# A change to a kernel

A Trainium2 kernel in raw Bass. Each change is traced through the code before it is run; then its result is given, and at the end why.

## The inputs

From the reference program:

~~~python
D_MODEL = 1024
BATCH = 1
SEQ = 256
DEPTH = 2
N_MEM = 256
MIX_HALF = D_MODEL // 2
A_HEADS = 4
A_HEAD_DIM = MIX_HALF // A_HEADS
DILATED_GROUPS = ((128, 1), (512, 4), (2048, 16))
PAD_MULTIPLE = 2048
RG_WIDTH = MIX_HALF
RG_BLOCKS = 4
RG_BLOCK_DIM = RG_WIDTH // RG_BLOCKS
RG_C = 8.0
CONV_WIDTH = 4
POOL_WINDOWS = (2, 4, 8, 16)
POOL_GROUP_DIM = D_MODEL // len(POOL_WINDOWS)
XA_HEADS = 4
XA_HEAD_DIM = D_MODEL // XA_HEADS
D_FF = 4 * D_MODEL
IN_COLS = 3 * MIX_HALF + 2 * RG_WIDTH
N_EVEN = (DEPTH + 1) // 2
N_ODD = DEPTH // 2
EPS = 1e-6
MEM_LEN = 256
HEAD_DIM = 64
N_CONV_GROUPS = 6
CONV_CH = N_CONV_GROUPS * HEAD_DIM
CONV_WIDTH_2 = 31
N_Q_HEADS = 6
N_KV_HEADS = 2
SWA_Q = N_Q_HEADS * HEAD_DIM
SWA_KV = N_KV_HEADS * HEAD_DIM
WINDOW = 128
BLOCK = 128
N_MEM_HEADS = 4
MEM_W = N_MEM_HEADS * HEAD_DIM
D_MIX = CONV_CH + SWA_Q + MEM_W
D_IN = 2 * CONV_CH + SWA_Q + 2 * SWA_KV + MEM_W
D_FF_2 = 2816
ROPE_THETA = 10000.0
_drawn_inputs = setup_inputs
def setup_inputs(seed=0):
    out = dict(first_inputs(seed))
    for name, value in second_inputs(seed + 1).items():
        if name != "x":
            out[name + "_2"] = value
    return out
def setup_inputs(seed=0):
    import zlib
    import numpy as np
    out = dict(_drawn_inputs(seed))
    spreads = {}
    factors = {'mem_norm_g': 8.0,
     'mix_norm_g': 4.711,
     'xattn_norm_g': 8.0,
     'ev_q_norm_g': 8.0,
     'ev_k_norm_g': 8.0,
     'ev_gate_a_b': 8.0,
     'ev_gate_x_b': 8.0,
     'xa_q_norm_g': 8.0,
     'xa_k_norm_g': 8.0,
     'ffn1_norm_2': 5.941,
     'mix_norm_2': 5.474,
     'conv_b_2': 3.491,
     'conv_ln_g_2': 18.051,
     'conv_ln_b_2': 21.975,
     'swa_q_norm_2': 8.0,
     'swa_k_norm_2': 8.0,
     'swa_sinks_2': 32.4,
     'mem_norm_2': 8.0,
     'mem_q_norm_2': 8.0,
     'mem_k_norm_2': 8.0,
     'ffn2_norm_2': 6.538}
    for name, (base, spread) in spreads.items():
        noise = np.random.default_rng([zlib.crc32(name.encode()), seed]).standard_normal(out[name].shape)
        drawn = base * np.exp(spread * noise) if base else spread * noise
        out[name] = __import__('jax').numpy.asarray(drawn.astype(out[name].dtype))
    for name, factor in factors.items():
        out[name] = (out[name] * factor).astype(out[name].dtype)
    return out
~~~

## The kernel

This version passes the check below. Parts that the changes do not touch are left out, as marked.

~~~python
from contextlib import ExitStack
import concourse.bass as bass
from concourse import mybir
import numpy as np
F32, F32R, BF16, I32 = mybir.dt.float32, mybir.dt.float32r, mybir.dt.bfloat16, mybir.dt.int32
ACT, ALU, AX = mybir.ActivationFunctionType, mybir.AluOpType, mybir.AxisListType
P = 128
S, D = 256, 1024
NT, KC = S // P, D // P
EPS = 1e-6
UNIT = 2048
SLOTS = 3
# ... lines 13 to 17 left out
    at, out = 0, {}
# ... lines 19 to 50 left out
    def mark(self, name, *key, n=1):
        signal = "vector_step" if name in VECTOR_STEPS else name
        sem = self.sem(signal)
        self.counts[signal] += n
        assert (name, key) not in self.values, (name, key)
        self.values[name, key] = self.counts[signal]
        return sem, n
    def landed(self, name, *key):
        return self.mark(name, *key, n=16)
    def at(self, name, *key):
        signal = "vector_step" if name in VECTOR_STEPS else name
        return self.sem(signal), self.known[name, key] if self.known else 1
class Buffers:
    def __init__(self, nc, ctx):
# ... lines 65 to 70 left out
        self.xT = sb("xT", [P, KC, 2, S], F32R)
# ... lines 72 to 104 left out
    def pair(self, bank):
        return self.ps[:, bank, :].rearrange("p (k n) -> p k n", k=2)
# ... lines 107 to 137 left out
    def k_rows(self, pair):
        return self.arena[:, 10 + pair, :].rearrange("p (t n) -> p t n", t=NT)
# ... lines 140 to 148 left out
L_FFA, L_CONV, L_QK, L_MQ, L_MK, L_MV, L_WO, L_FFB = 0, 33, 36, 38, 40, 41, 42, 46
# ... lines 150 to 159 left out
SWA, MEM = range(0, 6), range(6, 10)
class Window:
# ... lines 162 to 174 left out
    def scores(self, b, pair, t):
        n = P * self.tiles(pair, t)
        return b.ps[:, 2 * (pair % 2) + t, 0:2 * n].rearrange("p (s n) -> p s n", s=2)
    def tiles(self, pair, t):
        return t + 1 if pair < 3 else NT
    def column(self, pair, mm, t):
        return P * (2 * mm + t) - (P if pair < 3 and mm else 0)
    def width(self, pair):
        return 3 * P if pair < 3 else 4 * P
def window_rows(b, heads):
    if heads == SWA:
        at, dst = b.ps[:, 6:8, 0:390], b.arena[:, 9, 0:768]
    else:
        at, dst = b.ps[:, 4:6, 0:260], b.arena[:, 10, 512:1024]
# ... lines 189 to 194 left out
def tensor_program(nc, b, M):
    pe, ps, at, mark = nc.tensor, b.ps, M.at, M.mark
    ident = b.c("ident")
    def tile(out, u, j, src, k, first, last):
        s, cs = u % SLOTS, slice(j * P, j * P + P)
        pe.matmul(out, b.w_hi[:, s, cs], src[:, k, 0, :], start=first, stop=False)
        pe.matmul(out, b.w_lo[:, s, cs], src[:, k, 0, :], start=False, stop=False)
        return pe.matmul(out, b.w_hi[:, s, cs], src[:, k, 1, :], start=False, stop=last)
    def wide_tile(bank, u, j, src, k, first, last):
        s, cs = u % SLOTS, slice(j * P, j * P + P)
        hi, lo = b.w_hi[:, s, cs], b.w_lo[:, s, cs]
        if first:
            pe.matmul(ps[:, bank, :].rearrange("p (a n) -> p a n", a=2), hi, src[:, k, :, :], start=True, stop=False)
            return pe.matmul(ps[:, bank, 0:S], lo, src[:, k, 0, :], start=False, stop=last)
        pe.matmul(ps[:, bank, 0:S], lo, src[:, k, 0, :], start=False, stop=False)
        return pe.matmul(ps[:, bank, :].rearrange("p (a n) -> p a n", a=2), hi, src[:, k, :, :], start=False, stop=last)
    def up_unit(u, bank, of=None):
        pe.wait_ge(*at("lo", u))
        if of is None:
            for h in range(2):
                for k in range(KC):
                    last = wide_tile(bank + h, u, 2 * k + h, b.xT, k, k == 0, k == KC - 1)
        else:
            for k in range(KC):
                pe.wait_ge(*at("xlo", of, k))
                for h in range(2):
                    last = wide_tile(bank + h, u, 2 * k + h, b.xT, k, k == 0, k == KC - 1)
        last.then_inc(*mark("unit", u))
    def head_unit(u, bank, of=None):
        pe.wait_ge(*at("lo", u))
        out = b.pair(bank)
        for k in range(KC):
            if of is not None:
                pe.wait_ge(*at("xlo", of, k))
            for h in range(2):
                last = tile(out[:, h, :], u, 2 * k + h, b.xT, k, k == 0 and h == 0, k == KC - 1 and h == 1)
        last.then_inc(*mark("unit", u))
    def rows_part(u, out, t, src, ks, pitch, off, first, last_k):
        s, ts, n = u % SLOTS, slice(t * P, t * P + P), out.shape[-1]
        for j, k in enumerate(ks):
            cs = slice(off + j * pitch, off + j * pitch + n)
            h, l = src[:, k, 0, ts], src[:, k, 1, ts]
            pe.matmul(out, h, b.w_hi[:, s, cs], start=(first and j == 0), stop=False)
            pe.matmul(out, h, b.w_lo[:, s, cs], start=False, stop=False)
            last = pe.matmul(out, l, b.w_hi[:, s, cs], start=False, stop=(last_k and j == len(ks) - 1))
        return last
    def rows_units(u0, banks, src, halves, n, per_unit):
        for i, k in enumerate(range(0, KC, per_unit)):
            u, ks = u0 + i, list(range(k, k + per_unit))
            pe.wait_ge(*at("lo", u))
            for t in range(NT):
                for h in range(halves):
                    last = rows_part(u, ps[:, banks[t][h], 0:n], t, src, ks, halves * n, h * n, k == 0, k + per_unit == KC)
                if t == 0 and k + per_unit == KC:
                    last.then_inc(*mark("tile0", u))
            last.then_inc(*mark("unit", u))
    def value_unit(u, bank):
        pe.wait_ge(*at("lo", u))
# ... lines 253 to 273 stand in the diff
                    if bk < 3:
                        last.then_inc(*mark("xo", f, bk))
            last.then_inc(*mark("unit", u))
    def column_sums(name, src, bank, at_col=0):
        for t in range(NT):
            last = pe.matmul(ps[:, bank, at_col + t:at_col + t + 1], src[:, t * P:t * P + P], b.c("ones")[:, 0:1],
                             start=True, stop=True)
        last.then_inc(*mark("csum", name))
    def stream_sums(f, bank):
        pe.wait_ge(*(at("sqsum_x0") if f == "x0" else at("sqsum", f, KC - 1)))
        column_sums(f, b.acc(), bank)
    def memory_sums(tag, bank):
        pe.wait_ge(*at("sqsum_m", tag))
        column_sums(tag, b.acc_m(), bank)
    def spread(f, bank):
        pe.wait_ge(*at("diag", f))
        n = 2 if f == "ffn1_1" else 1
        pe.matmul(ps[:, bank, 0:n * S], b.c("ones"), b.ff[:, 2:2 + n, :].rearrange("p a n -> p (a n)"), start=True,
                  stop=True).then_inc(*mark("spread", f))
    def chunk_transposes(bank, rows, n):
        for j in range(n):
            last = pe.transpose(ps[:, bank, j * P:j * P + P], rows[:, j * P:(j + 1) * P], ident)
        return last
    def key_columns(l, pair, banks):
        tag = f"xk{l}{pair}"
        for t in range(NT):
            pe.wait_ge(*at("hrow", tag, t))
            chunk_transposes(banks[t], b.k_rows(pair)[:, t, :], 4).then_inc(*mark("ctr", tag, t))
    def scores(tag, i, hd, bank):
        masked = hd.get("neg") is not None
        if masked:
            pe.matmul(ps[:, bank, :], b.ident_b[:, :], hd["neg"], start=True, stop=False)
        for t in range(NT):
            for j, (q, k) in enumerate(zip(hd["q"], hd["k"])):
                last = pe.matmul(ps[:, bank, HALVES[t]], q[:, t * P:t * P + P], k, start=(j == 0 and not masked),
                                 stop=(j == len(hd["q"]) - 1 and (t == 1 or not masked)))
        last.then_inc(*mark("sc", tag, i))
    def turned(tag, i, bank):
        pb = b.pb(tag)[:, (i % 2) * 512:(i % 2) * 512 + 512].rearrange("p (t n) -> p t n", t=NT)
        pe.wait_ge(*at("pn", tag, i))
        for t in range(NT):
            for mm in range(NT):
                last = pe.transpose(ps[:, bank, mm * S + t * P:mm * S + t * P + P], pb[:, t, mm * P:mm * P + P], ident)
        last.then_inc(*mark("pt", tag, i))
    def product(tag, i, hd, bank):
        ptb = b.ptb(tag)[:, (i % 2) * 512:(i % 2) * 512 + 512]
        pe.wait_ge(*at("ptc", tag, i))
        for cc, (p0, p1, off) in enumerate(hd["place"]):
            for mm in range(NT):
                last = pe.matmul(ps[p0:p1, bank, off:off + S], hd["v"](mm, cc), ptb[:, mm * S:mm * S + S],
                                 start=(mm == 0), stop=(mm == NT - 1))
        last.then_inc(*mark("pv", tag, i))
    def feed_forward(f, u, gated, after_first, after_second, in_down=None):
        n = FF2_UPS if gated else FF1_UPS
# ... lines 328 to 349 left out
        for oc in range(KC):
# ... lines 351 to 353 left out
            for kc in range(per_out):
# ... lines 355 to 363 left out
                elif kc == per_out - 1:
# ... lines 365 to 369 left out
    def start_unit(u, bank):
        for k in range(KC):
# ... lines 372 to 374 left out
            for h in range(2):
                last = wide_tile(bank + h, u, 2 * k + h, b.xT, k, k == 0, k == KC - 1)
# ... lines 377 to 383 left out
    spread("x0", 4)
# ... lines 385 to 389 left out
    rows_units(U_QK, ((4, 5), (6, 7)), b.xT, 2, 512, 2)
    pe.wait_ge(*at("conv", 3))
# ... lines 392 to 400 left out
    rows_units(U_V, ((0,), (1,)), b.xT, 1, 512, 4)
# ... lines 402 to 409 left out
    def keys_pair(l, pair, banks):
        rows_units(U_KEYS[l][pair], ((banks[0],), (banks[1],)), b.memT, 1, 512, 4)
# ... lines 412 to 433 left out
        last = rows_part(u, ps[:, 6 + t, :], t, b.memT, [0, 1, 2, 3], 512, 0, True, False)
# ... lines 435 to 439 left out
        last = rows_part(u + 1, ps[:, 6 + t, :], t, b.memT, [4, 5, 6, 7], 512, 0, False, True)
# ... lines 441 to 450 left out
    def even_chunk(k):
        pe.wait_ge(*(at("ylo") if k < 4 else at("olo", "at0", 1 if k < 6 else 3)))
    out_projection(U_WO, "xat0", ((4, 5), (0, 1), (2, 3), (6, 7)), even_chunk)
# ... lines 454 to 457 left out
    def cross(l, f, out):
# ... lines 459 to 493 left out
        def chunk(k):
# ... lines 495 to 502 left out
            pe.wait_ge(*at("olo", tag, h))
        out_projection(U_O[l], out, ((0, 1), (2, 3), (4, 5), (6, 7)), chunk)
# ... lines 505 to 507 left out
    def spread_in_6(f):
        return lambda: spread(f, 6)
    feed_forward("mlp0", U_FF[0], False, sums_in_6("mlp0"), spread_in_6("mlp0"))
    pe.wait_ge(*at("lo", U_POOL))
    for g in range(4):
        for j in range(2):
            pe.wait_ge(*at("xlo", "mix1", 2 * g + j))
        for t in range(NT):
            s, ts, out = U_POOL % SLOTS, slice(t * P, t * P + P), ps[:, 2 * t + g // 2, HALVES[g % 2]]
            for j in range(2):
                h, l = b.xT[:, 2 * g + j, 0, ts], b.xT[:, 2 * g + j, 1, ts]
# ... lines 519 to 531 left out
        last = pe.matmul(ps[:, bank, off + P:off + S], b.slot2(6)[:, 1, kc * P:kc * P + P], am[:, 1, g, P:S],
                         start=False, stop=True)
# ... lines 534 to 550 left out
    for l in range(2):
        u0 = U_LAYER + PER_LAYER * l
        fa, mx, fb = f"ffn1_{l}", f"mix_{l}", f"ffn2_{l}"
# ... lines 554 to 567 left out
        spread(mx, 4)
        head_unit(u0 + L_CONV + 2, 2)
        rows_units(u0 + L_QK, ((5,), (6,)), b.xT, 1, 512, 4)
        pe.wait_ge(*at("factor", mx))
        rows_units(u0 + L_MQ, ((7,), (4,)), b.xT, 1, 384, 4)
# ... lines 573 to 580 left out
        pe.wait_ge(*at("scaled", f"conv{l}", 2))
# ... lines 582 to 605 left out
        def window_product(i):
            group, v = (SWA, W.v) if i < 3 else (MEM, W.mv)
# ... lines 608 to 628 left out
                pe.matmul(ps[:, 4, 0:S], b.tap_diagonal(j), yp[:, 2, j:j + S], start=(j == 0),
                          stop=(j == 30)).then_inc(*mark("tapmm", l, j))
        pe.wait_ge(*at("qkcol", l, 1))
        window_scores(0)
        window_scores(1)
        memory_tile(u0 + L_MV, 1, 6)
        third_channel(5)
        def memory_columns(name, rows):
            pe.wait_ge(*at("hrow", f"{name}{l}", 1))
            for t in range(NT):
                for j in range(2):
                    last = pe.transpose(ps[:, 5, (2 * t + j) * P:(2 * t + j + 1) * P], rows[:, t, j * P:(j + 1) * P], ident)
            last.then_inc(*mark("ctr", f"{name}{l}"))
        memory_columns("mk", W.mk_rows)
        def rows_turned(group):
            rows = window_rows(b, group)[1]
            pe.wait_ge(*at("orow", l, group.start))
            for k in range(len(group) // 2):
                bank = 2 if group == MEM else (6, 6, 7)[k]
                for t in range(NT):
                    last = pe.transpose(ps[:, bank, (k % 2) * S + t * P:(k % 2) * S + t * P + P], rows[:, t, k * P:k * P + P],
                                        ident)
            last.then_inc(*mark("otr", l, group.start))
        for i in range(5):
            window_turned(i)
            if i == 0:
                pe.wait_ge(*at("mkcol", l))
                memory_columns("mq", qr[:, :, 512:768])
                pe.wait_ge(*at("vcopy", tag, 1))
                pe.wait_ge(*at("mvcopy", l))
                pe.wait_ge(*at("hrow", f"mq{l}", 0))
            third_channel(5)
            if i == 3:
                pe.wait_ge(*at("third", l))
                pe.wait_ge(*at("mqcol", l))
            window_product(i)
            if i + 2 < 5:
                if i == 1:
                    pe.wait_ge(*at("mqcol", l))
                window_scores(i + 2)
            third_channel(4)
            if i == 3:
                rows_turned(SWA)
        def conv_sums():
            pe.wait_ge(*at("third", l))
            pe.wait_ge(*at("taps", l))
            for k in range(3):
                last = pe.matmul(ps[:, 3, 0:S], b.c("ones"), yc[:, k, :], start=(k == 0), stop=(k == 2))
            last.then_inc(*mark("chsum", l))
        def conv_variance():
            pe.wait_ge(*at("csq", l))
            for t in range(NT):
                for k in range(3):
                    last = pe.matmul(ps[:, 1, t:t + 1], lt[:, k, t * P:t * P + P], b.c("ones")[:, 0:1], start=(k == 0),
# ... lines 683 to 703 stand in the diff
def down_ends(gated):
    per_out = 2 * (FF2_UPS if gated else FF1_UPS)
    ends = {((i + 1) * per_out - 1) // 16: i for i in range(KC)}
    return [ends.get(d) for d in range(per_out // 2)]
def out_ready(M, f, u, gated, i):
    per_out = 2 * (FF2_UPS if gated else FF1_UPS)
    tiles = (i + 1) * per_out
    first = u + (2 * FF2_UPS if gated else FF1_UPS)
    return M.at("oc", f, i) if tiles % 16 else M.at("unit", first + tiles // 16 - 1)
def scalar_program(nc, b, M, d):
    act, ps, at, mark, landed = nc.scalar, b.ps, M.at, M.mark, M.landed
    done_units = [0]
    def highs(upto):
        while done_units[0] <= min(upto, N_UNITS - 1):
            u = done_units[0]
            s, w = u % SLOTS, width(u)
            act.wait_ge(*at("d_w%d" % s, u))
            if u >= SLOTS:
                act.wait_ge(*at("unit", u - SLOTS))
            act.activation(b.w_hi[:, s, 0:w], b.raw[:, s, 0:w], ACT.Copy).then_inc(*mark("hi", u))
            done_units[0] += 1
    def gain_of(f):
        return b.g1("g_joined") if f == "ffn1_1" else b.gain(f)
    def x_high(f, c):
        act.activation(b.xT[:, c, 0, :], b.x[:, c, :], ACT.Copy, scale=gain_of(f)[:, c:c + 1]).then_inc(*mark("xhi", f, c))
    def x_chunk(f, c):
        act.wait_ge(*at("xadd", f, c))
        if f == "out":
            if c >= 4:
                act.wait_ge(*at("sqsum", f, max(c - 4, 1)))
            act.activation(b.sq(c), b.x[:, c, :], ACT.Square).then_inc(*mark("sq", f, c))
            act.activation(b.tmp[:, c // 2, HALVES[c % 2]], b.x[:, c, :], ACT.Copy,
                           scale=b.gain("final_1")[:, c:c + 1]).then_inc(*mark("xg", c))
            return
        x_high(f, c)
        if f == "ffn1_1":
            if c >= 2:
                act.wait_ge(*at("sqsum", f, c - 2))
                act.wait_ge(*at("sqsum_j", c - 2))
            act.activation(b.ff[:, 2 + c % 2, :], b.x[:, c, :], ACT.Square).then_inc(*mark("sq", f, c))
            act.activation(b.ff[:, 4 + c % 2, :], b.x[:, c, :], ACT.Square,
                           scale=b.gain("final_0")[:, c:c + 1]).then_inc(*mark("sq_j", c))
            return
        if c >= 4:
            act.wait_ge(*at("sqsum", f, max(c - 4, 1)))
        act.activation(b.sq(c), b.x[:, c, :], ACT.Square).then_inc(*mark("sq", f, c))
    def x_pair(f, bk):
        act.wait_ge(*at("xadd", f, 2 * bk + 1))
        for c in (2 * bk, 2 * bk + 1):
            x_high(f, c)
        if bk >= 2:
            act.wait_ge(*at("sqsum", f, 2 * bk - 3))
        act.activation(b.sq_pair(bk), b.x[:, 2 * bk:2 * bk + 2, :], ACT.Square).then_inc(*mark("sq", f, 2 * bk + 1))
    def factor(f, bank):
        act.wait_ge(*at("spread", f))
        if f == "ffn1_1":
            act.activation(b.ff[:, 1, :], ps[:, bank, S:2 * S], ACT.Copy).then_inc(*mark("factor_j"))
        act.activation(b.factor(), ps[:, bank, 0:S], ACT.Copy).then_inc(*mark("factor", f))
    def second_half(u, tmp, bank, name, j, free=None):
# ... lines 763 to 765 left out
        act.activation(tmp, ps[:, bank:bank + 2, S:2 * S], ACT.Copy).then_inc(*mark("half", name, j))
# ... lines 767 to 787 left out
    def turned(tag, i, bank):
# ... lines 789 to 791 left out
        act.activation(b.ptb(tag)[:, (i % 2) * 512:(i % 2) * 512 + 512], ps[:, bank, :],
                       ACT.Copy).then_inc(*mark("ptc", tag, i))
    def head_high(tag, i, ks, bank, free):
        n = ks.stop - ks.start
        act.wait_ge(*at("unit", free))
        act.wait_ge(*at("pv", tag, i))
        act.activation(b.xT[:, ks, 0, :], ps[:, bank, 0:n * S].rearrange("p (k n) -> p k n", k=n),
                       ACT.Copy).then_inc(*mark("ohi", tag, i))
    def key_copies(tag, dst8, banks, pair):
        for t in range(NT):
            act.wait_ge(*at("ctr", tag, t))
            act.activation(dst8[:, 4 * pair:4 * pair + 4, t * P:t * P + P],
                           ps[:, banks[t], :].rearrange("p (k n) -> p k n", k=4), ACT.Copy).then_inc(*mark("kcol", tag, t))
    def value_copy(l, h, bank):
        act.wait_ge(*at("unit", U_VALUES[l][h]))
        act.wait_ge(*at("root", "mem1"))
        for t in range(NT):
            c = act.activation(b.vx()[:, t, 256 * h:256 * h + 256], ps[:, bank, HALVES[t]], ACT.Copy,
                               scale=b.stat[:, RM][:, t:t + 1])
        c.then_inc(*mark("vxcopy", l, h))
    def memory_high(tag, src, c):
        act.activation(b.memT[:, c, 0, :], src[:, c, :], ACT.Copy, scale=b.gain(tag)[:, c:c + 1]).then_inc(*mark("mhi", tag, c))
    def feed_forward(f, u, gated, nxt, spare=None):
        n = FF2_UPS if gated else FF1_UPS
        for j in range(n):
            if gated:
# ... lines 818 to 829 left out
                act.activation(b.hT[:, 2 * j:2 * j + 2, 0, :], b.hid(6), ACT.Copy).then_inc(*mark("hhi", f, j))
            else:
# ... lines 832 to 836 left out
                act.activation(b.hT[:, 2 * j:2 * j + 2, 0, :], b.hid(4 + j % 2), ACT.Copy).then_inc(*mark("hhi", f, j))
        for dn, oc in enumerate(down_ends(gated)):
            v = u + (2 * n if gated else n) + dn
            if oc is not None:
# ... lines 841 to 843 left out
                act.activation(b.ff[:, 0, :], ps[:, 4 + oc % 4, S:2 * S], ACT.Copy).then_inc(*mark("ohalf", f, oc))
# ... lines 845 to 859 left out
    for half in range(2):
# ... lines 861 to 865 left out
        act.activation(b.w_hi[:, 0, cs], b.raw[:, 0, cs], ACT.Copy).then_inc(*mark("hi_half", half))
# ... lines 867 to 917 left out
    for t in range(NT):
        act.activation(b.arena[:, 7, t * 512:t * 512 + 512], ps[:, t, :], ACT.Copy,
# ... lines 920 to 922 left out
    for t in range(NT):
        act.wait_ge(*at("ctr", "k", t))
        act.activation(b.quad(4)[:, :, t * P:t * P + P], ps[:, 6 + t, :].rearrange("p (k n) -> p k n", k=4),
                       ACT.Copy).then_inc(*mark("kcol", "k", t))
# ... lines 927 to 929 left out
    def key_squares(l, pair, banks):
        u = U_KEYS[l][pair]
        if pair:
            act.wait_ge(*at("hms", f"xk{l}0", 1))
        head_squares(f"xk{l}{pair}", [ps[:, banks[t], :] for t in range(NT)], [b.half(15, t) for t in range(NT)],
# ... lines 935 to 954 left out
    act.activation(b.xT[:, 0:4, 0, :], b.quad(8), ACT.Copy).then_inc(*mark("yhi"))
# ... lines 956 to 963 left out
    for bk in range(4):
        x_pair("xat0", bk)
    highs(U_WO + 6)
    def cross(l, out):
# ... lines 968 to 1003 left out
        for bk in range(4):
            x_pair(out, bk)
# ... lines 1006 to 1018 left out
    for t in range(NT):
        act.activation(b.slot2(6)[:, t, :].rearrange("p (a n) -> p a n", a=2), ps[:, 2 * t:2 * t + 2, :], ACT.Copy,
# ... lines 1021 to 1024 left out
    for bk in range(4):
        x_pair("xat1", bk)
# ... lines 1027 to 1057 left out
    for l in range(2):
        u0 = U_LAYER + PER_LAYER * l
        fa, mx, fb = f"ffn1_{l}", f"mix_{l}", f"ffn2_{l}"
# ... lines 1061 to 1069 left out
        act.wait_ge(*at("scaled", f"conv{l}", 2))
        act.activation(z6[:, 3:6, :], z6[:, 3:6, :], ACT.Sigmoid).then_inc(*mark("conv_sg", l))
        others = iter(range(31))
        def diagonals(n):
            act.wait_ge(*at("d_par", l))
            for _ in range(n):
# ... lines 1076 to 1080 left out
                act.activation(b.tap_diagonal(j), b.c("ident"), ACT.Copy,
# ... lines 1082 to 1090 left out
        for t, bank in enumerate((7, 4)):
            act.wait_ge(*at("tile0", u0 + L_MQ + 1) if t == 0 else at("unit", u0 + L_MQ + 1))
            act.activation(W.v[:, t, :, 0:64], ps[:, bank, 256:384].rearrange("p (h c) -> p h c", h=2), ACT.Copy,
# ... lines 1094 to 1098 left out
        def sides(dst, src, scale=1.0):
            for side in range(2):
                ss = slice(64 * side, 64 * side + 64)
                i = act.activation(dst[ss, side, :], src[ss, :], ACT.Copy, scale=scale if scale == 1.0 else scale[ss, :])
            return i
        for t in range(NT):
            ts = slice(t * P, t * P + P)
            act.wait_ge(*at("ctr", f"qk{l}", t))
            act.activation(W.q[:, :, ts], ps[:, 1 + t, 0:384].rearrange("p (k n) -> p k n", k=3), ACT.Copy)
# ... lines 1108 to 1116 left out
                src, n = W.scores(b, i, t), P * W.tiles(i, t)
                for side in range(2):
                    at0 = W_NM + WH * t + 2 * i + side
                    e = act.activation(W.p[i % 2][:, t, side, 0:n], src[:, side, :], ACT.Exp, bias=b.stat[:, at0:at0 + 1])
            e.then_inc(*mark("ex", tag, i))
        def turned_copy(i):
            act.wait_ge(*at("pt", tag, i))
            if i >= 2:
                act.wait_ge(*at("pv", tag, i - 2))
            n = W.width(i)
            act.activation(W.pt[i % 2][:, :, 0:n], ps[:, W.banks[i % 2], 0:n], ACT.Copy).then_inc(*mark("ptc", tag, i))
        def memory_keys():
            act.wait_ge(*at("ctr", f"mk{l}"))
            for t in range(NT):
                for j in range(2):
                    q = sides(W.mk[:, j, :, t * P:t * P + P], ps[:, 5, (2 * t + j) * P:(2 * t + j + 1) * P],
                              b.lp("mk_g")[:, j:j + 1])
            q.then_inc(*mark("mkcol", l))
        def memory_queries():
            act.wait_ge(*at("ctr", f"mq{l}"))
            act.wait_ge(*at("mq_gain", l))
            pv = ps[:, 5, :].rearrange("p (t k n) -> p k t n", t=NT, k=2)
            for j in range(2):
                q = act.activation(W.mq[:, j, :].rearrange("p (t n) -> p t n", t=NT), pv[:, j, :, :], ACT.Copy,
                                   scale=b.lp("mq_g")[:, j:j + 1])
            q.then_inc(*mark("mqcol", l))
        highs(u0 + L_MK + 3)
        soft(0)
        soft(1)
        act.wait_ge(*at("unit", u0 + L_MV))
        act.wait_ge(*at("root", f"mem2_{l}"))
        for t in range(NT):
            c = act.activation(W.mv[:, t, :, 0:64], ps[:, 6, HALVES[t]].rearrange("p (h c) -> p h c", h=4), ACT.Copy,
                               scale=b.stat[:, RM][:, t:t + 1])
        c.then_inc(*mark("mvcopy", l))
        memory_keys()
        for i in range(5):
            turned_copy(i)
            if i == 0:
                memory_queries()
            if i in (1, 2, 3):
                soft(i + 1)
            if i == 2:
                act.wait_ge(*at("sinkarg", l))
                sk = b.by_head(W_SINK, SWA)
                act.activation(sk, sk, ACT.Exp).then_inc(*mark("sinkexp", l))
            if i < 2:
                diagonals(8 + 4 * i)
            if i == 0:
                highs(u0 + L_MV + 3)
            if i == 2:
                diagonals(8)
                act.wait_ge(*at("tapmm", l, 30))
                act.activation(yc[:, 2, :], ps[:, 4, 0:S], ACT.Identity, bias=b.lp("conv_b")[:, 2:3]).then_inc(*mark("third", l))
# ... lines 1171 to 1180 stand in the diff
            sg = act.activation(lt[:, k, :], yc[:, k, :], ACT.Sigmoid, scale=b.lp("ln_g")[:, k:k + 1],
                                bias=b.lp("ln_b")[:, k:k + 1])
        sg.then_inc(*mark("csg", l))
        act.wait_ge(*at("conv_gate", l))
        act.activation(b.xT[:, 5:8, 0, :], ya, ACT.Copy).then_inc(*mark("ychi", l))
        highs(u0 + L_WO + 5)
        for bk in range(4):
            x_pair(fb, bk)
        highs(u0 + L_WO + 6)
        feed_forward(fb, u0 + L_FFB, True, "ffn1_1" if l == 0 else "out", memory_in_down(1) if l == 0 else None)
    for p in range(2):
        act.wait_ge(*at("done", 2 * p + 1))
        act.dma_start(d["out"][:, 2 * (2 * p + 1):2 * (2 * p + 1) + 2, :],
                      b.tmp[:, 4 + 2 * p + 1, :].rearrange("p (k n) -> p k n", k=2)).then_inc(*landed("d_out_b", p))
def vector_program(nc, b, M, d):
    dve, ps, at, mark = nc.vector, b.ps, M.at, M.mark
    done_units = [1]
    def lows(upto):
        while done_units[0] <= min(upto, N_UNITS - 1):
            u = done_units[0]
            done_units[0] += 1
            s, w = u % SLOTS, width(u)
            dve.wait_ge(*at("hi", u))
            dve.tensor_tensor(b.w_lo[:, s, 0:w], b.raw[:, s, 0:w], b.w_hi[:, s, 0:w].bitcast(F32),
                              ALU.subtract).then_inc(*mark("lo", u))
    def gain_of(f):
        return b.g1("g_joined") if f == "ffn1_1" else b.gain(f)
    def x_low(f, c):
        dve.wait_ge(*at("xhi", f, c))
        dve.scalar_tensor_tensor(b.xT[:, c, 1, :], b.x[:, c, :], gain_of(f)[:, c:c + 1], b.xT[:, c, 0, :].bitcast(F32),
                                 ALU.mult, ALU.subtract).then_inc(*mark("xlo", f, c))
    def x_pairs(f, u0):
        def add(bk):
            dve.wait_ge(*(at("xo", f, bk) if bk < 3 else at("unit", u0 + 3)))
            xs = b.x[:, 2 * bk:2 * bk + 2, :]
            dve.tensor_tensor(xs, b.pair(4 + bk), xs, ALU.add).then_inc(*mark("xadd", f, 2 * bk + 1))
        def low(bk):
            x_low(f, 2 * bk)
            x_low(f, 2 * bk + 1)
        add(0)
        add(1)
        low(0)
        add(2)
        low(1)
        add(3)
        low(2)
        low(3)
    def mean(f, bank):
        dve.wait_ge(*at("csum", f))
        dve.tensor_scalar(b.stat[:, EM], ps[:, bank, 0:2], EPS / D, EPS * EPS, ALU.mult, ALU.add).then_inc(*mark("em", f))
        dve.tensor_scalar(b.stat[:, MS], ps[:, bank, 0:2], 1.0 / D, EPS, ALU.mult, ALU.add).then_inc(*mark("ms", f))
    def memory_mean(tag, bank):
        dve.wait_ge(*at("csum", tag))
        dve.tensor_scalar(b.stat[:, EMM], ps[:, bank, 0:2], EPS / D, EPS * EPS, ALU.mult, ALU.add)
# ... lines 1235 to 1287 left out
    def key_rows(l, pair, banks):
        head_norms(f"xk{l}{pair}", [b.k_rows(pair)[:, t, :] for t in range(NT)], [ps[:, banks[t], :] for t in range(NT)],
                   [b.half(15, t) for t in range(NT)], 2, 256, 32 + 4 * pair, EMM, ("ms_m", "mem1"))
# ... lines 1291 to 1321 left out
    def head_low(tag, i, ks, bank):
        n = ks.stop - ks.start
        dve.wait_ge(*at("ohi", tag, i))
        dve.tensor_tensor(b.xT[:, ks, 1, :], ps[:, bank, 0:n * S].rearrange("p (k n) -> p k n", k=n),
                          b.xT[:, ks, 0, :].bitcast(F32), ALU.subtract).then_inc(*mark("olo", tag, i))
    def feed_forward(f, u, gated, nxt, spare=None, in_up=None):
# ... lines 1328 to 1372 left out
        for dn, oc in enumerate(down_ends(gated)):
# ... lines 1374 to 1424 left out
    def even_conv(ch):
# ... lines 1426 to 1428 left out
        for j in range(1, 4):
# ... lines 1430 to 1432 left out
            i.then_inc(*(mark("conv", ch) if j == 3 else mark("conv_tap", ch, j)))
# ... lines 1434 to 1457 left out
    for l, (q, k, w) in enumerate((("ev_q", "ev_k", P), ("xq0", "xk0", 256), ("xq1", "xk1", 256))):
# ... lines 1459 to 1516 left out
    dve.tensor_tensor(b.xT[:, 0:4, 1, :], b.quad(8), b.xT[:, 0:4, 0, :].bitcast(F32), ALU.subtract).then_inc(*mark("ylo"))
# ... lines 1518 to 1635 left out
    for l in range(2):
        u0 = U_LAYER + PER_LAYER * l
        fa, mx, fb = f"ffn1_{l}", f"mix_{l}", f"ffn2_{l}"
# ... lines 1639 to 1655 left out
        def conv_scaled(j):
            dve.wait_ge(*at("factor", mx))
            dve.wait_ge(*at("unit", u0 + L_CONV + j))
            dve.tensor_tensor(z6[:, 2 * j:2 * j + 2, :], b.pair(j), wide_factor(2),
                              ALU.mult).then_inc(*mark("scaled", f"conv{l}", j))
# ... lines 1661 to 1671 left out
        def run_taps(n):
            for _ in range(n):
                j, ch = next(taps, (None, None))
                if j is None:
                    return
                if j == 0:
                    dve.wait_ge(*at("glu", l))
                    i = dve.tensor_scalar(yc[:, ch, :], yp[:, ch, 0:S], cw[:, ch:ch + 1], b.lp("conv_b")[:, ch:ch + 1],
                                          ALU.mult, ALU.add)
                else:
                    dve.wait_ge(*at("tap", l, j - 1, ch))
                    i = dve.scalar_tensor_tensor(yc[:, ch, :], yp[:, ch, j:j + S], cw[:, 3 * j + ch:3 * j + ch + 1],
                                                 yc[:, ch, :], ALU.mult, ALU.add)
                i.then_inc(*(mark("taps", l) if (j, ch) == (30, 1) else mark("tap", l, j, ch)))
        run_taps(4)
        lows(u0 + L_QK + 3)
        run_taps(4)
# ... lines 1689 to 1707 left out
        dve.tensor_tensor(x2, x2, r1, ALU.add).then_inc(*mark("rot", l))
        lows(u0 + L_MQ + 3)
        head_norms(f"mq{l}", [qr[:, t, 512:768] for t in range(NT)], [ps[:, bank, 0:256] for bank in (7, 4)],
                   [b.arena[:, 14, 512 + 256 * t:768 + 256 * t] for t in range(NT)], 4, 64, 32, EM, ("em", mx))
        tag = f"sw{l}"
        head_norms(f"mk{l}", [W.mk_rows[:, t, :] for t in range(NT)], [ps[:, 5, HALVES[t]] for t in range(NT)],
                   [W.mk_junk[:, t, :] for t in range(NT)], 4, 64, 64, EMM, ("ms_m", f"mem2_{l}"))
        def soft(i):
            nm = b.by_head(W_NM, range(2 * i, 2 * i + 2))
            dve.wait_ge(*at("sc", tag, i))
            for t in range(NT):
                m = dve.tensor_reduce(nm[:, t, :], W.scores(b, i, t), AX.X, ALU.max, negate=True)
            if i < 3:
                m.then_inc(*mark("rowmax", tag, i))
                dve.wait_ge(*at("neg_sink", l))
                dve.wait_ge(*at("rowmax", tag, i))
                sink = b.stat[:, W_NSINK + 2 * i:W_NSINK + 2 * i + 2].unsqueeze(1).broadcast_to([P, NT, 2])
                m = dve.tensor_tensor(nm, nm, sink, ALU.min)
            m.then_inc(*mark("mx", tag, i))
        soft(0)
        soft(1)
        def sink_arguments():
            dve.wait_ge(*at("mx", tag, 2))
            dve.tensor_tensor(b.by_head(W_SINK, SWA), b.by_head(W_NM, SWA), b.lp("sinks").unsqueeze(1).broadcast_to([P, NT, 6]),
                              ALU.add).then_inc(*mark("sinkarg", l))
        def normalized_rows(group):
            den, n = b.by_head(W_DEN, group), len(group)
            src, dst = window_rows(b, group)
            sums = src[:, :, :, 64]
            dve.wait_ge(*at("pv", tag, group[-1] // 2))
            if group == SWA:
                dve.wait_ge(*at("sinkexp", l))
                dve.tensor_tensor(den, sums, b.by_head(W_SINK, SWA), ALU.add).then_inc(*mark("den", tag, 0))
                dve.wait_ge(*at("den", tag, 0))
            dve.reciprocal(den, den if group == SWA else sums).then_inc(*mark("rden", tag, group.start))
            dve.wait_ge(*at("rden", tag, group.start))
            for t in range(NT):
                o = dve.tensor_tensor(dst[:, t, :].rearrange("p (h c) -> p h c", h=n), src[:, t, :, 0:64],
                                      den[:, t, :].unsqueeze(2).broadcast_to([P, n, 64]), ALU.mult)
            o.then_inc(*mark("orow", l, group.start))
        def row_lows(group):
            dve.wait_ge(*at("ohi", tag, group.start))
            parts = ((slice(3, 5), b.pair(2)),) if group == MEM else ((slice(0, 2), b.pair(6)), (slice(2, 3), ps[:, 7:8, 0:S]))
            for ks, src in parts:
                o = dve.tensor_tensor(b.xT[:, ks, 1, :], src, b.xT[:, ks, 0, :].bitcast(F32), ALU.subtract)
            o.then_inc(*mark("olo", tag, group.start))
        lows(u0 + L_MQ + 4)
        run_taps(9)
        soft(2)
        run_taps(3)
        lows(u0 + L_MK + 3)
        sink_arguments()
        soft(3)
        run_taps(8)
# ... lines 1762 to 1776 stand in the diff
        g.then_inc(*mark("diag", f"conv{l}"))
        dve.wait_ge(*at("spread", f"conv{l}"))
        dve.tensor_tensor(yc, yc, ps[:, 1, 0:S].unsqueeze(1).broadcast_to([P, 3, S]), ALU.mult).then_inc(*mark("cnormed", l))
        dve.wait_ge(*at("cnormed", l))
        for k in range(3):
            g = dve.tensor_scalar(ya[:, k, :], yc[:, k, :], b.lp("ln_g")[:, k:k + 1], b.lp("ln_b")[:, k:k + 1],
                                  ALU.mult, ALU.add)
        g.then_inc(*mark("caffine", l))
        dve.wait_ge(*at("caffine", l))
        dve.wait_ge(*at("csg", l))
        dve.tensor_tensor(ya, ya, lt, ALU.mult).then_inc(*mark("conv_gate", l))
        dve.wait_ge(*at("ychi", l))
        dve.tensor_tensor(b.xT[:, 5:8, 1, :], ya, b.xT[:, 5:8, 0, :].bitcast(F32),
                          ALU.subtract).then_inc(*mark("yclo", l))
        lows(u0 + L_WO + 3)
        lows(u0 + L_WO + 4)
        x_pairs(fb, u0 + L_WO)
        lows(u0 + L_WO + 6)
        feed_forward(fb, u0 + L_FFB, True, "ffn1_1" if l == 0 else "out", memory_in_down(1) if l == 0 else None)
    mean("out", 0)
    diagonal("out")
    dve.wait_ge(*at("spread", "out"))
    for p in range(4):
        dve.wait_ge(*at("xg", 2 * p + 1))
        dve.tensor_tensor(b.hid(4 + p), b.hid(p), ps[:, 0, 0:S].unsqueeze(1).broadcast_to([P, 2, S]),
                          ALU.mult).then_inc(*mark("done", p))
def gpsimd_program(nc, b, M):
    pool, at, mark = nc.gpsimd, M.at, M.mark
    def power(dst, src, n, done):
        pool.tensor_tensor(dst, src, b.mhalf[:, 0:n], ALU.pow).then_inc(*done)
    def root(f):
        pool.wait_ge(*at("ms", f))
        power(b.stat[:, RX], b.stat[:, MS], 2, mark("root", f))
    def memory_root(tag):
        pool.wait_ge(*at("ms_m", tag))
        power(b.stat[:, RM], b.stat[:, MM], 2, mark("root", tag))
    def head_roots(tag, col, heads):
        for t in range(NT):
            pool.wait_ge(*at("hms", tag, t))
            ss = b.stat[:, col + t * heads:col + (t + 1) * heads]
            power(ss, ss, heads, mark("hroot", tag, t))
    def key_roots(l, pair):
        head_roots(f"xk{l}{pair}", 32 + 4 * pair, 2)
    def query_roots(l):
        for h in range(4):
            pool.wait_ge(*at("qms", l, h))
            ss = b.stat[:, HEADS + 2 * h:HEADS + 2 * h + 2]
            power(ss, ss, 2, mark("qroot", l, h))
    def square_sums(f, pairs):
        for c in range(1, KC):
            pool.wait_ge(*at("sq", f, c | 1 if pairs else c))
            if c == 1 and not pairs:
                pool.wait_ge(*at("sq", f, 0))
            if c > 1:
# ... lines 1831 to 1871 left out
    pool.wait_ge(*at("conv", 3))
# ... lines 1873 to 1885 left out
    for l in range(2):
        fa, mx, fb = f"ffn1_{l}", f"mix_{l}", f"ffn2_{l}"
# ... lines 1888 to 1911 left out
        power(b.stat[:, W_VAR], b.stat[:, W_VAR], 2, mark("root", f"conv{l}"))
        square_sums(fb, True)
        root(fb)
# ... lines 1915 to 1917 left out
    sp, at, landed = nc.sync, M.at, M.landed
# ... lines 1919 to 1963 left out
def _layout(i):
# ... lines 1965 to 1977 left out
    order = [0, 3, 1, 4, 2, 5]
    for l in range(2):
        w = i["w_in_2"][l]
        q = w[:, 768:1152].reshape(D, 6, 64)[:, order].reshape(D, 384)
# ... lines 1982 to 1984 left out
        wo = np.concatenate([wo[384:768].reshape(6, 64, D)[order].reshape(384, D), wo[768:], wo[0:384]], 0)
# ... lines 1986 to 2013 left out
    for l in range(2):
# ... lines 2015 to 2019 left out
        put(d, LAYER, "sinks", i["swa_sinks_2"][l][order])
# ... lines 2021 to 2038 left out
    for g, w in enumerate((2, 4, 8, 16)):
# ... lines 2040 to 2063 left out
~~~

## The check

Each version is built for the chip and then run in the instruction-level simulator with its race detector on. The run must end, and the outputs must be finite and agree with the reference within bounds. A version can fail by a data race, a semaphore race, a deadlock, NaN or inf, wrong values, a read of memory that it has not written, or a refusal by the build. The simulator fills memory that was never written with NaN and refuses most reads of bytes that still belong to an earlier tile. The race detector takes semaphore waits and drains, with what follows from them, as order. Queue order serves between TensorE's matmuls and transposes, except in the row-tile case below; on another engine it does not order a compute instruction's write after an earlier compute instruction's read, whatever the distance. It also counts as data races, when nothing orders them, two engines on one PSUM bank and 32-partition quadrant, reads included; two matmuls from different row tiles of one tiling mode into one bank and quadrant; and two Pool instructions in which different Q7 cores both read or both write the same 16 partitions, the cores being counted from each operand's start partition. A wait on an engine's compute instruction covers its earlier compute instructions. Most reads of SBUF or PSUM bytes last written under another tensor's name are refused, padding included.

## Change 1, to the kernel above

~~~diff
--- before.py
+++ after.py
@@ -253,21 +253,24 @@
         for t in range(NT):
             last = rows_part(u, ps[:, bank, HALVES[t]], t, b.memT, list(range(KC)), S, 0, t == 0, t == 1)
         last.then_inc(*mark("unit", u))
-    def out_projection(u0, f, order, wait_chunk, wait_bank=None, first_banks=range(4)):
+    def out_projection(u0, f, order, wait_chunk, before=None, first_banks=range(4)):
         for i, ks in enumerate(order):
             u = u0 + i
             pe.wait_ge(*at("lo", u))
-            for k in ks:
-                wait_chunk(k)
-            for bk in range(4) if i else first_banks:
-                out = b.pair(4 + bk)
-                if i == 0 and wait_bank:
-                    wait_bank(bk)
-                if i < 3:
-                    for j, k in enumerate(ks):
+            if i < 3:
+                for j, k in enumerate(ks):
+                    wait_chunk(k)
+                    for bk in first_banks if i + j == 0 else range(4):
+                        out = b.pair(4 + bk)
+                        if before:
+                            before(k, bk)
                         for h in range(2):
-                            last = tile(out[:, h, :], u, 8 * j + 2 * bk + h, b.xT, k, i == 0 and j == 0 and h == 0, False)
-                else:
+                            last = tile(out[:, h, :], u, 8 * j + 2 * bk + h, b.xT, k, i + j + h == 0, False)
+            else:
+                for k in ks:
+                    wait_chunk(k)
+                for bk in range(4):
+                    out = b.pair(4 + bk)
                     for h in range(2):
                         for j, k in enumerate(ks):
                             last = tile(out[:, h, :], u, 8 * j + 2 * bk + h, b.xT, k, False, j == 1 and h == 1)
@@ -683,21 +686,20 @@
                                      stop=(k == 2))
             last.then_inc(*mark("csum", f"conv{l}"))
         def chunk(k):
-            if k == 0:
-                conv_sums()
-                pe.wait_ge(*at("olo", tag, 0))
-            elif k == 2:
-                spread(f"conv{l}", 1)
-            elif k == 3:
-                pe.wait_ge(*at("olo", tag, 6))
+            if k in (0, 3):
+                pe.wait_ge(*at("olo", tag, 2 * k))
             elif k == 5:
                 pe.wait_ge(*at("yclo", l))
-        def bank_free(bk):
-            if bk == 0:
+        def before(k, bk):
+            if (k, bk) == (0, 0):
                 rows_turned(MEM)
-            if bk == 1:
+            if (k, bk) == (3, 0):
+                conv_sums()
+            if (k, bk) == (4, 0):
                 conv_variance()
-        out_projection(u0 + L_WO, fb, ((0, 1), (2, 3), (4, 5), (6, 7)), chunk, bank_free, (2, 3, 0, 1))
+            if (k, bk) == (4, 3):
+                spread(f"conv{l}", 1)
+        out_projection(u0 + L_WO, fb, ((0, 1), (2, 3), (4, 5), (6, 7)), chunk, before, (2, 3, 0, 1))
         feed_forward(fb, u0 + L_FFB, True, sums_in_6(fb), spread_in_6(fb), memory_2(1) if l == 0 else None)
     stream_sums("out", 0)
     spread("out", 0)
@@ -1171,10 +1173,10 @@
         act.wait_ge(*at("otr", l, SWA.start))
         act.activation(b.xT[:, 0:2, 0, :], b.pair(6), ACT.Copy)
         act.activation(b.xT[:, 2, 0, :], ps[:, 7, 0:S], ACT.Copy).then_inc(*mark("ohi", tag, SWA.start))
+        act.wait_ge(*at("otr", l, MEM.start))
+        act.activation(b.xT[:, 3:5, 0, :], b.pair(2), ACT.Copy).then_inc(*mark("ohi", tag, MEM.start))
         act.wait_ge(*at("centred", l))
         act.activation(lt, yc, ACT.Square).then_inc(*mark("csq", l))
-        act.wait_ge(*at("otr", l, MEM.start))
-        act.activation(b.xT[:, 3:5, 0, :], b.pair(2), ACT.Copy).then_inc(*mark("ohi", tag, MEM.start))
         highs(u0 + L_WO + 3)
         act.wait_ge(*at("cnormed", l))
         for k in range(3):
@@ -1762,15 +1764,18 @@
         soft(4)
         lows(u0 + L_MV + 3)
         normalized_rows(SWA)
+        run_taps(8)
+        row_lows(SWA)
+        run_taps(10)
+        normalized_rows(MEM)
+        run_taps(8)
+        row_lows(MEM)
         run_taps(62)
-        row_lows(SWA)
         dve.wait_ge(*at("chsum", l))
         dve.scalar_tensor_tensor(yc, ps[:, 3, 0:S].unsqueeze(1).broadcast_to([P, 3, S]), -1.0 / 384, yc, ALU.mult,
                                  ALU.add).then_inc(*mark("centred", l))
-        normalized_rows(MEM)
         dve.wait_ge(*at("csum", f"conv{l}"))
         dve.tensor_scalar(b.stat[:, W_VAR], ps[:, 1, 0:2], 1.0 / 384, EPS, ALU.mult, ALU.add).then_inc(*mark("cms", l))
-        row_lows(MEM)
         dve.wait_ge(*at("root", f"conv{l}"))
         for t in range(NT):
             g = dve.tensor_scalar(b.ff[:, 2, t * P:t * P + P], b.c("ident"), b.stat[:, W_VAR][:, t:t + 1], None, ALU.mult)
~~~

### Trace

1. Hunks in order.
 - `out_projection`: `wait_bank` becomes `before(k, bk)`. For `i < 3` the nest becomes k, then bank, then h, over PSUM banks 4 to 7. The start condition becomes `i + j + h == 0`. The fourth unit keeps its loop.
 - `chunk` and `before`: `rows_turned(MEM)` (bank 2) goes at (0,0), `conv_sums` (bank 3) at (3,0), `conv_variance` (bank 1) at (4,0), and `spread` (bank 1) at (4,3).
 - Scalar: the MEM `ohi` copy (bank 2 to `xT[:, 3:5, 0]`) moves ahead of the `centred` wait.
 - Vector: `row_lows(SWA)`, `normalized_rows(MEM)` and `row_lows(MEM)` move in among the taps.

2. Accumulation flags. At i=0, j=0, k=0 the banks run in the order bk 2, 3, 0, 1, which is banks 6, 7, 4, 5. In each, h=0 has start True and h=1 has start False. The Trainium skill's PSUM page says a starting matmul clears the bits of the whole 2 KiB bank, so h=1 finds clear bits and overwrites. At j=1 the sum is at least 1, so nothing restarts. At i=2, `i+j+h` is 2 or more. Each bank is started exactly once, before any accumulation. Weight columns remain `8*j + 2*bk + h`. At i=3, j=1 and h=1 carries stop, and `xo` stays inside the bank loop of the else branch. The product is the same sum, in nearly the same order.

3. Are the `xT` chunks ready when they are read? k=0 waits `olo(tag, 0)`, where `SWA.start` is 0. That mark follows both parts, `slice(0, 2)` and `slice(2, 3)`, so it serves k=0, 1 and 2. k=3 waits `at("olo", tag, 2 * k)` = 6, which is `MEM.start` and covers 3:5, hence k=4. k=5 waits `yclo`, which covers 5:8. Keys 0 and 6 are the ones `row_lows` marks.

4. Banks 6 and 7. The last readers before projection are the SWA `ohi` and `row_lows(SWA)`. PE waits `olo` 0 before the first tile in bank 6, and DVE waits `ohi` before its own read. No two engines overlap there.

5. Banks 4 and 5. MEM products of pairs 3 and 4 stand there, read by `normalized_rows(MEM)`. Bank 4 is touched only after `before(0, 0)`, whose `rows_turned` waits `orow(l, 6)`. Bank 5 follows it in PE order. The third-channel reader of bank 4 was already waited for at i==3 through `third`. Could tap matmuls still come after that? The calls shown give 5 + 9 + 9 + 5 = 28, and 4 more after product 2 reach all 31 before i==3. Banks 4 and 5 are safe.

6. Bank 2 at `rows_turned(MEM)`. Its old users include the scores of pair 3, read by DVE and ACT. Earlier versions had the `taps` wait in front, which is now gone. DVE's `soft(3)` lies before `orow` MEM, which is waited for. ACT's `ex` and `ptc` copies lie before the SWA `ohi`, covered through `olo` 0. Afterwards ACT reads bank 2 on `otr`, and DVE reads on `ohi`. PE waits `olo` 6 long before any later use of bank 2. This suspicion closes on those two waits.

7. Bank 3 at (3,0). The same waits cover the earlier readers. `conv_sums` itself waits `third` and `taps`, so `yc` is complete. The chain `chsum`, `centred`, `csq` remains. PE's `conv_variance` waits `csq` and writes bank 1 columns 0 and 1. DVE reads them for `cms`, Pool roots them, and DVE writes `diag`. `spread` at (4,3) waits `diag`, therefore it follows the read of bank 1.

8. Could the new DVE order lock? DVE at `row_lows(SWA)` waits `ohi` SWA, then `otr` SWA. PE issues that after product 3, needing `orow` SWA (already issued by DVE), `third`, `mqcol` and `ptc` 3, none of which needs the later DVE items. ACT's `soft(4)` needs `mx` 4, which DVE issued before `normalized_rows(SWA)`. `normalized_rows(MEM)` waits `pv` 4, and PE reaches that without `olo`. `row_lows(MEM)` waits `ohi` MEM, needing `otr` MEM. PE there needs `lo(u0+42)`, `olo` 0 and `orow` MEM, all issued earlier on DVE. ACT no longer stands at `centred` before this copy; in the old ACT order this would have locked, and the third hunk removes that.

9. Weight units. `lows(u0 + L_MV + 3)` reaches 41+3 = 44, which is L_WO+2. So i=0, 1, 2 have their low parts before the final taps. Unit 45 needs `hi(45)`, which waits `unit(42)`. Unit 42 ends without `csq` or `yclo`. ACT issues `highs(45)` after `csq`, and DVE issues `lows(45)` after `yclo`. PE needs it only at i=3. At i=2, k=4 issues variance and spread before `chunk(5)` waits `yclo`, so the normalization can proceed. No cycle appears.

10. Taps. Two DVE channels give 62. The calls 8, 10 and 8 are followed by `run_taps(62)`, which exhausts whatever is left and marks `taps`. Each tap waits on its predecessor in the same channel. The in-place `centred` waits `chsum`, which follows `taps` and `third`. `cnormed` reads centred `yc` after `csum`, which follows `csq` and so `centred`.

11. Semaphore values. `olo`, `ohi`, `otr`, `orow` and `rden` keep the order SWA then MEM, each on one engine. A shared `vector_step` is counted in issue order by `mark`, so moved entries get new values.

12. Memory written earlier than before. `normalized_rows(MEM)` writes `b.arena[:, 10, 512:1024]`, and the two copies write `xT[:, 3:5]`, while taps still read `yp` and update `yc`. Does `yp` share those bytes? Old code wrote the MEM rows while `yc` was live and with `lt` being written, so those are apart. The placement of `yp` and of `W` is in left-out lines. Buffers of `W` read by pair 4 are finished by `pv` 4. `xT[:, 3:5]` was last read by PE units before `otr` MEM. For `yp` the question stays open without evidence of a clash.

13. Other callers. `even_chunk(4)` and `even_chunk(5)` have identical waits, as do 0 to 3 and 6 to 7, so interleaving changes nothing. Cross's `chunk` has left-out lines and ends on `olo(tag, h)`. It now runs for k=1 after tiles of k=0. If the waits and work belong to even k, it is sound; the deciding lines are not visible. Neither caller passes `before`, so the default None holds.

14. Weighing: flags, banks, unit flow and wait cycles all close. The riskiest new access is the early MEM row path: bank 2, closed by `orow` and `olo` 0, and the arena 10 rows, whose neighbours are unseen. The forecast is a pass, with leftover doubt on `yp` placement and on cross's `chunk`.

Verdict before the run: it passes the check (chance of passing: 82 in 100).

### Result

The version passed the check. It also gave the right result on a Trainium2 chip.

## Why change 1 passed

A near version deadlocked:

~~~text
DeadlockException: Deadlock detected!
simulate(): machine quiescent with 56 timeline(s) still parked — deadlock:
  core 0 I-12727: parked on SemWait { wait: SyncWait { sync_type: semaphore, id: 229, ant_name: Some("orow"), wait_mode: sem_ge_imm, wait_value: Some(2), wait_reg: None }, receive_overhead_ns: 29 }
  core 0 I-12744: pa
~~~

From that version to this one:

~~~diff
--- before.py
+++ after.py
@@ -1174,8 +1174,8 @@
         act.activation(b.xT[:, 0:2, 0, :], b.pair(6), ACT.Copy)
         act.activation(b.xT[:, 2, 0, :], ps[:, 7, 0:S], ACT.Copy).then_inc(*mark("ohi", tag, SWA.start))
+        act.wait_ge(*at("otr", l, MEM.start))
+        act.activation(b.xT[:, 3:5, 0, :], b.pair(2), ACT.Copy).then_inc(*mark("ohi", tag, MEM.start))
         act.wait_ge(*at("centred", l))
         act.activation(lt, yc, ACT.Square).then_inc(*mark("csq", l))
-        act.wait_ge(*at("otr", l, MEM.start))
-        act.activation(b.xT[:, 3:5, 0, :], b.pair(2), ACT.Copy).then_inc(*mark("ohi", tag, MEM.start))
         highs(u0 + L_WO + 3)
         act.wait_ge(*at("cnormed", l))
@@ -1765,13 +1765,16 @@
         lows(u0 + L_MV + 3)
         normalized_rows(SWA)
+        run_taps(8)
+        row_lows(SWA)
+        run_taps(10)
+        normalized_rows(MEM)
+        run_taps(8)
+        row_lows(MEM)
         run_taps(62)
-        row_lows(SWA)
         dve.wait_ge(*at("chsum", l))
         dve.scalar_tensor_tensor(yc, ps[:, 3, 0:S].unsqueeze(1).broadcast_to([P, 3, S]), -1.0 / 384, yc, ALU.mult,
                                  ALU.add).then_inc(*mark("centred", l))
-        normalized_rows(MEM)
         dve.wait_ge(*at("csum", f"conv{l}"))
         dve.tensor_scalar(b.stat[:, W_VAR], ps[:, 1, 0:2], 1.0 / 384, EPS, ALU.mult, ALU.add).then_inc(*mark("cms", l))
-        row_lows(MEM)
         dve.wait_ge(*at("root", f"conv{l}"))
         for t in range(NT):
~~~

The decisive place is the wait loop between TensorE and VectorE. The new `before(k, bk)` runs `rows_turned(MEM)` at (0, 0), which waits `orow` for MEM. `conv_sums`, the only source of `chsum`, comes later, at (3, 0), after `chunk(3)` has waited `olo` 6.

In the near version VectorE still had `normalized_rows(MEM)` after `dve.wait_ge(*at("chsum", l))`. TensorE then waits for `orow`, and VectorE waits for a `chsum` that TensorE cannot reach. The message fits: a wait on `orow` for value 2, which is the MEM mark of the first layer, since SWA's is 1. The second parked instruction is cut off, so the message does not name the other side; that it is `chsum` follows from the order of the code.

The passing version issues `normalized_rows(MEM)` and `row_lows(MEM)` before `chsum` is waited for. ScalarE's MEM copy must move as well. Behind `centred` it would hold `ohi`, so `row_lows(MEM)` would never finish and VectorE would never write `centred`. That half-moved version was not run.

The rule comes from the code: each engine's program meets its waits in order, so a producer must not stand behind a wait that depends on its consumer. Before this change TensorE ran `conv_sums` in `chunk(0)`, ahead of `rows_turned(MEM)`, and that protected the old VectorE order.

The trace in hindsight. The forecast was right. Step 8 decided it: it has `orow` MEM "issued earlier on DVE" and sees that the old ACT order "would have locked". It did not spell out that the old VectorE order also locks, through `chsum`, which is the near version's fault.

Recounted: the `third_channel` calls ask for 5 + 9 + 9 + 9 = 32 taps by the end of i = 2, enough for all 31; two channels give 62; 41 + 3 = 44 is `L_WO` + 2.

Step 12 left the placement of `yp` open and step 13 the left-out lines of cross's `chunk`. The pass shows no fault from either in the checked run, and the chip gave the right result.

To carry over. When a transpose or sum moves within one engine's program, list the waits now in front of each signal it gives, and check on every other engine that the awaited producer is not issued behind a wait for that same signal.
